# A change to a kernel

A Trainium2 kernel in raw Bass. Each change is traced through the code before it is run; then its result is given, and at the end why.

## The inputs

From the reference program:

~~~python
D_MODEL = 1024
BATCH = 1
SEQ = 1024
DEPTH = 1
CHUNK = 64
RET_HEADS = 8
RET_DQK = 64
RET_DV = 128
SB_HEADS = 8
SB_DH = 64
SB_BLOCK = 128
D_FF = 4 * D_MODEL
ROPE_BASE = 10000.0
EPS = 1e-6
RET_QK = RET_HEADS * RET_DQK
RET_V = RET_HEADS * RET_DV
SB_W = SB_HEADS * SB_DH
IN_SPLITS = (RET_QK, RET_QK, RET_V, RET_V, SB_W, SB_W, SB_W, D_MODEL, D_MODEL)
D_IN = 2 * RET_QK + 2 * RET_V + 3 * SB_W + 2 * D_MODEL
kernel_name = "hybrid_retention_stickbreaking_block"
_drawn_inputs = setup_inputs
def setup_inputs(seed: int = 0) -> dict:
    key = jax.random.key(seed)
    ks = jax.random.split(key, 18)
    nrm = jax.random.normal
    f32 = jnp.float32
    x = nrm(ks[0], (BATCH, SEQ, D_MODEL), f32)
    c = nrm(ks[1], (BATCH, D_MODEL), f32)
    offset = jax.random.randint(ks[2], (BATCH, 1), 0, 256, dtype=jnp.int32) * CHUNK
    positions = (offset + jnp.arange(SEQ, dtype=jnp.int32)[None, :]).astype(jnp.int32)
    ada_w = nrm(ks[3], (DEPTH, D_MODEL, 6 * D_MODEL), f32) * D_MODEL ** -0.5
    ada_b = 0.01 * nrm(ks[4], (DEPTH, 6 * D_MODEL), f32)
    pre_mix_g = 1.0 + 0.02 * nrm(ks[5], (DEPTH, D_MODEL), f32)
    post_mix_g = 1.0 + 0.02 * nrm(ks[6], (DEPTH, D_MODEL), f32)
    pre_ffn_g = 1.0 + 0.02 * nrm(ks[7], (DEPTH, D_MODEL), f32)
    post_ffn_g = 1.0 + 0.02 * nrm(ks[8], (DEPTH, D_MODEL), f32)
    w_in = nrm(ks[9], (DEPTH, D_MODEL, D_IN), f32) * D_MODEL ** -0.5
    ret_gn_g = 1.0 + 0.02 * nrm(ks[10], (DEPTH, RET_V), f32)
    w_ret_branch = nrm(ks[11], (DEPTH, RET_V, D_MODEL), f32) * RET_V ** -0.5
    w_sb_branch = nrm(ks[12], (DEPTH, SB_W, D_MODEL), f32) * SB_W ** -0.5
    w_out = nrm(ks[13], (DEPTH, D_MODEL, D_MODEL), f32) * D_MODEL ** -0.5
    w_ff1 = nrm(ks[14], (DEPTH, D_MODEL, D_FF), f32) * D_MODEL ** -0.5
    w_ff2 = nrm(ks[15], (DEPTH, D_FF, D_MODEL), f32) * D_FF ** -0.5
    return {"x": x, "c": c, "positions": positions, "ada_w": ada_w, "ada_b": ada_b,
            "pre_mix_g": pre_mix_g, "post_mix_g": post_mix_g, "pre_ffn_g": pre_ffn_g,
            "post_ffn_g": post_ffn_g, "w_in": w_in, "ret_gn_g": ret_gn_g,
            "w_ret_branch": w_ret_branch, "w_sb_branch": w_sb_branch, "w_out": w_out,
            "w_ff1": w_ff1, "w_ff2": w_ff2}
def setup_inputs(seed=0):
    import zlib
    import numpy as np
    out = dict(_drawn_inputs(seed))
    spreads = {}
    factors = {'ada_b': 3.199,
     'pre_mix_g': 3.441,
     'post_mix_g': 4.805,
     'pre_ffn_g': 53.121,
     'post_ffn_g': 81.11,
     'ret_gn_g': 60.729}
    for name, (base, spread) in spreads.items():
        noise = np.random.default_rng([zlib.crc32(name.encode()), seed]).standard_normal(out[name].shape)
        drawn = base * np.exp(spread * noise) if base else spread * noise
        out[name] = __import__('jax').numpy.asarray(drawn.astype(out[name].dtype))
    for name, factor in factors.items():
        out[name] = (out[name] * factor).astype(out[name].dtype)
    return out
~~~

## The kernel

This version passes the check below. Parts that the changes do not touch are left out, as marked.

~~~python
import math
from contextlib import ExitStack
import numpy as np
import concourse.bass as bass
from concourse import mybir
P = 128
D = 1024
S = 1024
T = S // P
KC = D // P
HALF = 512
CHUNK = 64
# ... lines 13 to 15 left out
IN_SPLITS = (512, 512, 1024, 1024, 512, 512, 512, D, D)
PIECE = 2048
RAW = PIECE // 2
# ... lines 19 to 35 stand in the diff
TL_MERGE = TL_RET + RET_G * RET_TILES
TL_OUT = TL_MERGE + MERGE_G * MERGE_TILES
TL_FF = TL_OUT + OUT_G * OUT_TILES
EA_STICK = 0
# ... lines 40 to 46 stand in the diff
EV_MERGE = EV_RET + 12 * RET_G
ADA_V = 8
RAW_STICK = 0
RAW_STICK_IT = 6
# ... lines 51 to 61 stand in the diff
FIRST_UNIT = tuple(k for k, u in enumerate(UNITS) if u[3])
LAST_UNIT = tuple(k for k, u in enumerate(UNITS) if u[1] == 0)
STICK_TILE = ([("q", 0, 0), ("k", 0, 0)] +
# ... lines 65 to 84 left out
TT = ((0, 0), (1, 0), (0, 1), (1, 1))
# ... lines 86 to 95 left out
FF_PLAIN = 2
Q1, Q2, Q6, Q7, Q5, Q4, Q3 = range(7)
O_R11, O_R12, O_S2, O_S3, O_S1, O_R22, O_S4 = range(7)
Q_WSLOT = (0, 1, 2, 3, 0, 1, 2)
Q_RING = (0, 1, 2, 0, 1, 2, 0)
# ... lines 101 to 104 left out
LAST_T = (4, 5, 6, 7, 0, 1, 2, 3)
SUM_SLOT = tuple((p + 1) % 3 for p in range(8))
# ... lines 107 to 110 left out
def w_unit(g):
    return FF_UNITS * FF_PLAIN + W_UNITS * (g - FF_PLAIN)
# ... lines 113 to 119 stand in the diff
RING_AT = (((2, 6), (0, 4)), ((6, 6), (4, 4)), ((6, 6), (4, 4)), ((6, 6), None))
# ... lines 121 to 126 stand in the diff
SUM_STORE = {f + n: (k, pair) for k, f in enumerate(SUM_FIRST) for n, pair in ((5, 0), (8, 1))}
class Steps:
    def __init__(self, eng, sem):
        self.eng, self.sem, self.n, self.add = eng, sem, 0, None
    def __call__(self, instruction):
        self.n += 1
        instruction.then_inc(self.sem, 1)
        self.eng.wait_ge(self.sem, self.n if self.add is None else self.add + self.n)
    def enter(self, it, per):
        self.add, self.first, self.per = it * per, self.n, per
    def leave(self, turns):
        assert self.n - self.first == self.per, (self.n - self.first, self.per)
        self.n, self.add = self.first + turns * self.per, None
def build_block(nc, x, wstream, ada, ada_rows, smalls, pos, ident, maskd, dprime, adab, postg, out, m1_dram, mods, x2_dram, ops, aops):
    f32, f32r, bf16, i32 = mybir.dt.float32, mybir.dt.float32r, mybir.dt.bfloat16, mybir.dt.int32
    ALU, ACT = mybir.AluOpType, mybir.ActivationFunctionType
    ds = bass.ds
    ctx = ExitStack()
    with ctx:
        def sem(name):
            return ctx.enter_context(nc.semaphore(name))
        def sb(name, shape, dt, c=ctx):
            return c.enter_context(nc.sbuf_tensor(name, shape, dt))
        w_hi = sb("w_hi", [P, 2, PIECE], f32r)
        with ExitStack() as c:
            w_val = sb("w_val", [P, 4, RAW], f32, c)
        w_lo = sb("w_lo", [P, 2, PIECE], f32r)
        raw = sb("raw", [P, 2, RAW], f32)
# ... lines 155 to 161 left out
        zero = sb("zero", [P, 1], f32)
        cosT = sb("cosT", [P, T, 32], f32)
        sinT = sb("sinT", [P, T, 32], f32)
# ... lines 165 to 170 stand in the diff
            hid = sb("hid", [P, 4, S], f32, c)
            w2 = sb("w2", [P, 4, RAW], f32, c)
            gtg2 = sb("gtg2", [P, D], f32, c)
            hs = sb("hs", [P, 2, HALF], f32, c)
            with ExitStack() as c2:
# ... lines 176 to 180 left out
        extra = sb("extra", [P, 2, 4, HALF], f32r)
# ... lines 182 to 218 left out
        with ExitStack() as c:
            r_hi = sb("r_hi", [P, KC, S], f32r, c)
            r_lo = sb("r_lo", [P, KC, S], f32r, c)
# ... lines 222 to 230 left out
            with ExitStack() as c2:
                m1 = sb("m1", [P, KC, S], f32, c2)
                gate = sb("gate", [P, 2, HALF], f32, c2)
# ... lines 234 to 244 left out
        w_hi4, w_lo4 = (w[:, :, :].rearrange("p a (b n) -> p (a b) n", b=2) for w in (w_hi, w_lo))
# ... lines 246 to 249 left out
        def sum_parts(k, n):
            slot, cols = SUM_SLOT[2 * k + n // 2], slice(n % 2 * HALF, (n % 2 + 1) * HALF)
# ... lines 252 to 266 left out
        ps = ctx.enter_context(nc.psum_tensor("ps", [P, 8, HALF], f32))
        pg = ps[:, 0:4, :]
        px = ps[:, 4:8, :]
        o_banks = ps[:, 3:5, 0:RET_DV]
        s_banks = ps[:, 5:7, 0:P]
        kv_bank = ps[:, 7, 0:2 * RET_DV]
        def chunk_bank(u):
# ... lines 274 to 283 stand in the diff
            return ps[:, n, :] if n < 2 else ps[:, 3, :] if n % 2 == 0 else ps[:, 7, :]
        def z_bank(x, w):
            return ps[:, x % 3, 0:w]
# ... lines 287 to 290 left out
        gemm_done = sem("gemm_done")
        ev_act, ev_dve = sem("ev_act"), sem("ev_dve")
# ... lines 293 to 306 left out
        ret_raw, rr_in = [sem("ret_raw0"), sem("ret_raw1")], [sem("rr_in_x"), sem("rr_in_a"), sem("rr_in_b")]
        ret_val, r_wsum, r_wph, r_whi, r_wlo, rot_part = sem("ret_val"), sem("r_wsum"), sem("r_wph"), sem("r_whi"), sem("r_wlo"), sem("rot_part")
        kdec_done, s_done, st_ready, kv_done = sem("kdec_done"), sem("s_done"), sem("st_ready"), sem("kv_done")
        state_done, o_done, o_copied = sem("state_done"), sem("o_done"), sem("o_copied")
# ... lines 311 to 316 stand in the diff
            sem("y_root"), sem("x2_root"), sem("x2_ready"), sem("x2_out"), sem("n2_x"), sem("n2_tr"), sem("n2_sc"), sem("n2_split"))
        ff_sq, ff_hi, ff_lo, ff_s = sem("ff_sq"), sem("ff_hi"), sem("ff_lo"), sem("ff_s")
# ... lines 319 to 327 left out
        def _(sp):
            def load(src, slot, after):
                if after is not None:
                    sp.wait_ge(*after)
                sp.dma_start(raw[:, slot, :], src).then_inc(raw_full[slot], 16)
# ... lines 333 to 388 left out
            for g in range(RET_G):
# ... lines 390 to 401 left out
                ret_load(1, g, BGB, r_wlo, 9 * g + 7)
                if g + 1 < RET_G:
                    ret_load(0, g + 1, B12, r_wlo, 9 * g + 8)
                    if g == 0:
                        sums_load(g + 1, 0, m1_out, 32)
                    sums_load(g + 1, 1, gemm_done, tl + 10)
# ... lines 408 to 414 stand in the diff
                         (w_split, 4 * n + 2 * slot - 2))
            def unit(g, j):
                return wstream[ds(2 * PC_FF + 8 * g + j, 1), :, :].rearrange("a p n -> (a p) n")
            def ff_second(g, b, after):
                sp.wait_ge(*after)
# ... lines 420 to 495 left out
        def _(pool):
            def piece(n, use, slot, free):
                if free is not None:
                    pool.wait_ge(gemm_done, free)
                for h in range(2):
                    part = slice(h * RAW, (h + 1) * RAW)
                    pool.wait_ge(raw_full[h], 16 * use)
                    nc.gpsimd.tensor_tensor(w_hi[:, slot, part], raw[:, h, :], zero[:, 0:1].broadcast_to([P, RAW]), ALU.add).then_inc(w_split, 1)
                    pool.wait_ge(w_split, 4 * n + 2 * h + 1)
                    nc.gpsimd.tensor_tensor(w_lo[:, slot, part], raw[:, h, :], w_hi[:, slot, part].bitcast(f32),
                                            ALU.subtract).then_inc(w_split, 1)
# ... lines 507 to 527 left out
            for g in range(RET_G):
# ... lines 529 to 540 left out
                pool.wait_ge(r_wsum, 4 * g + 1)
                ret_high(2 * g + 2, s1, w_val[:, s1, :])
                ret_low(s1, w_val[:, s1, :])
                pool.wait_ge(ret_raw[1], 16 * (5 * g + 2))
                ret_sum(raw[:, 0, :], raw[:, 1, :], raw[:, 0, :], ALU.subtract)
                if g:
                    pool.wait_ge(rnorm_done, 16 * g)
                pool.wait_ge(ret_raw[1], 16 * (5 * g + 3))
                ret_low(s2, raw[:, 1, :], r_whi, 7 * g + 1)
                pool.wait_ge(ret_val, 16 * (g + 1))
                pool.wait_ge(r_wsum, 4 * g + 2)
                ret_sum(w_val[:, s3, :], w_val[:, s3, :], raw[:, 0, :], ALU.add)
                pool.wait_ge(r_wsum, 4 * g + 3)
# ... lines 554 to 556 left out
                pool.wait_ge(r_wsum, 4 * g + 4)
                ret_low(s3, raw[:, 0, :])
                ret_low(s1, w_val[:, s1, :], r_whi, 7 * g + 4)
                pool.wait_ge(ret_raw[1], 16 * (5 * g + 4))
                ret_low(s2, raw[:, 1, :], r_whi, 7 * g + 5)
                pool.wait_ge(ret_raw[0], 16 * (2 * g + 2))
# ... lines 563 to 575 stand in the diff
                for h in range(2):
                    part = slice(h * RAW, (h + 1) * RAW)
                    pool.wait_ge(out_whi, 2 * (j - 5) + h + 1)
                    nc.gpsimd.tensor_tensor(w_lo[:, j % 2, part], raw[:, h, :], w_hi[:, j % 2, part].bitcast(f32),
# ... lines 580 to 582 left out
            def low(g, u, slot, src):
                pool.wait_ge(ff_whi, FF_UNITS * g + u + 1)
                add(w_lo4[:, slot, :], src, w_hi4[:, slot, :].bitcast(f32), ALU.subtract).then_inc(ff_wlo, 1)
# ... lines 586 to 698 left out
            w_low(FF_G - 1, 8, 0, b21)
            w_low(FF_G - 1, 9, 1, b12)
# ... lines 701 to 711 stand in the diff
                last.then_inc(sem, 1)
            def piece_T(n, slot, xh, xl, free, bank=lambda j: pg[:, j % 4, :], chunks=KC, cols=256, order=TT, after=None):
                pe.wait_ge(w_split, 4 * n + 4)
                for j, (m, th) in enumerate(order):
                    if free(j) is not None:
                        pe.wait_ge(*free(j))
                    tile(bank(j),
                         lambda k: tuple(w[:, slot, k * cols + m * P:k * cols + (m + 1) * P] for w in (w_hi, w_lo)),
                         lambda k: (xh[:, k, th * HALF:(th + 1) * HALF], xl[:, k, th * HALF:(th + 1) * HALF]),
                         chunks)
                    if after:
                        after(j)
            def piece_N(n, slot, xh, xl, free, chunks=KC, cols=256, after=None, tiles=range(T), bank=lambda t: pg[:, t % 4, 0:256], ready=None):
                pe.wait_ge(w_split, 4 * n + 4)
                for t in tiles:
                    if free(t) is not None:
                        pe.wait_ge(*free(t))
# ... lines 729 to 735 stand in the diff
            pe.wait_ge(masks_in, 32)
            pe.wait_ge(dve_own, 1)
# ... lines 738 to 774 left out
            def passes(outp, hi, lo, r_hi_, r_lo_, start, stop, skip=False):
                nc.tensor.matmul(outp, hi, r_hi_, start=start, stop=False, skip_group_check=skip)
                nc.tensor.matmul(outp, hi, r_lo_, start=False, stop=False, skip_group_check=skip)
                return nc.tensor.matmul(outp, lo, r_hi_, start=False, stop=stop, skip_group_check=skip)
# ... lines 779 to 898 left out
            def ret_group(g):
# ... lines 900 to 945 left out
                def g_steps(lo, hi):
                    for step in range(lo, hi):
                        (m, th), k = TT[step // KC], step % KC
                        out_ = pg[:, step // KC, :]
# ... lines 950 to 990 left out
            def r_transposed(g, u):
                th, h = divmod(u, 2)
                pe.wait_ge(rnorm_done, 16 * g + 8 * (th + 1))
                if u >= 2:
                    pe.wait_ge(r_gated, 4 * g + u - 1)
                for q in range(4):
                    last = nc.tensor.transpose(px[:, u % 2, q * P:(q + 1) * P],
                                               qk[:, 4 * th + q, h * P:(h + 1) * P], id_f[:, :])
# ... lines 999 to 1013 stand in the diff
                if u >= 4:
                    pe.wait_ge(n2_split, 2 * (u - 3))
                for q in range(4):
                    src = xb[:, q, c * P:(c + 1) * P] if th else x_lo[:, 2 * q + c // 4, (c % 4) * P:(c % 4 + 1) * P]
                    last = nc.tensor.transpose(px[:, u % 4, q * P:(q + 1) * P], src, id_f[:, :])
                last.then_inc(n2_tr, 1)
            for p in range(OUT_G):
                if p == 4:
                    pe.wait_ge(mix_lo, 10)
                def after(t):
                    idx = 4 * p + t % 4 - 24
                    if 0 <= idx < 4:
# ... lines 1026 to 1033 stand in the diff
                return tuple(w[:, slot, c * HALF:(c + 1) * HALF] for w in (w_hi4, w_lo4))
            def hidden_half(slot, c, t):
                return tuple(f[:, slot, c, t * P:(t + 1) * P] for f in (f_hi, f_lo))
            def ff_hidden(g, order):
                for j, (c, th) in enumerate(order):
                    pe.wait_ge(ff_wlo, FF_UNITS * g + c + 1)
                    if j >= 4 or isinstance(g, int) and g == 0:
                        pe.wait_ge(ev_act, EA_FF + 8 * g + j - 3)
                    else:
                        pe.wait_ge(ff_ev, FF_EVS * g - FF_EVS + E_P3 + j + 1)
                    tile(pg[:, j % 4, :],
                         lambda k: tuple(w[:, c, k * P:(k + 1) * P] for w in (w_hi4, w_lo4)),
                         lambda k: tuple(r_[:, k, th * HALF:(th + 1) * HALF] for r_ in (r_hi, r_lo)), KC,
                         ready=(lambda k: (n2_split, 4 * j + 2 * k + 2)) if isinstance(g, int) and g == 0 and j % 4 == 0 else None)
# ... lines 1048 to 1079 left out
            def hidden_product(g, q, banks, start, free):
                turn, slot = g - FF_PLAIN, Q_RING[q]
# ... lines 1082 to 1143 left out
        def _(act):
# ... lines 1145 to 1284 left out
            def ret_group(g):
# ... lines 1286 to 1314 left out
                for i in range(T):
                    act.wait_ge(qk_tr, 8 * g + i + 1)
                    nc.scalar.activation(qkT[:, i, :], px[:, i % 2, 0:256], ACT.Copy).then_inc(qkT_ready, 1)
# ... lines 1318 to 1321 left out
                for i in range(T):
                    act.wait_ge(o_done, 8 * g + i + 1)
                    nc.scalar.activation(qk[:, i, :].rearrange("p (h n) -> p h n", h=2),
                                         o_banks, ACT.Copy).then_inc(o_copied, 1)
# ... lines 1326 to 1329 left out
                for j in range(4):
                    act.wait_ge(gemm_done, tl + 14 + j + 1)
                    if j >= 2:
                        act.wait_ge(ev_dve, EV_RET + 12 * g + 8 + j - 1)
                    nc.scalar.activation(wide[:, j % 2, :], pg[:, j % 4, :], ACT.Sigmoid).then_inc(sig_done, 1)
            for g in range(RET_G):
# ... lines 1336 to 1351 stand in the diff
            act.dma_start(gtg1, halves(mods[0:1, :].broadcast_to([P, D]))).then_inc(rows_in, 16)
            act.dma_start(x_hi[:, 0:2, :], halves(adab[2:3, :].broadcast_to([P, D]))).then_inc(rows_in, 16)
            act.dma_start(x_hi[:, 2:4, :], halves(postg[0:1, :].broadcast_to([P, D]))).then_inc(rows_in, 16)
# ... lines 1355 to 1357 left out
            def root_mean_square(src, mean, root, sem, squares=scratch):
                own(nc.scalar.activation(squares, src, ACT.Square, scale=D ** -0.5, accum_out=mean))
                nc.scalar.activation(root, mean, ACT.Sqrt, bias=tiny[:, 91:92]).then_inc(sem, 1)
            def square_y(t):
                act.wait_ge(ev_act, EA_OUT + (16 if t < 4 else 29 + t - 4))
# ... lines 1363 to 1372 left out
            def out_high(j, h):
                act.wait_ge(raw_full[h], 16 * (RAW_OUT // 2 + j + 1))
                act.wait_ge(gemm_done, TL_OUT + OUT_TILES * (j - 1))
                nc.scalar.activation(w_hi[:, j % 2, h * RAW:(h + 1) * RAW], raw[:, h, :], ACT.Copy).then_inc(out_whi, 1)
            def ff_high(c):
                act.wait_ge(raw_full[c % 2], 16 * (RAW_FF // 2 + c // 2 + 1))
                act.wait_ge(gemm_done, TL_FF - 4 if c < 2 else TL_FF)
                nc.scalar.activation(w_hi4[:, c, :], raw[:, c % 2, :], ACT.Copy).then_inc(ff_whi, 1)
            act.wait_ge(cols_ready, 1)
            for e in range(OUT_TILES * OUT_G):
                p, q = divmod(e % 16, 4)
                idx = e - 16
                act.wait_ge(gemm_done, TL_OUT + e + 1)
                if e % 16 == 0:
                    act.wait_ge(mix_lo, 6 if e == 0 else 10)
                nc.scalar.activation(y[:, 4 * (e // 16) + q, p * 256:(p + 1) * 256], pg[:, e % 4, 0:256], ACT.Copy).then_inc(ev_act, 1)
                if idx == -1:
                    act.wait_ge(gtg_ready, 1)
                    for t in range(4, 7):
# ... lines 1392 to 1429 left out
            def sums_high(k):
                for n, ready in enumerate((5, 6, 6, 8)):
                    hi, _, value = sum_parts(k, n)
                    act.wait_ge(s_val, 12 * k + ready)
                    nc.scalar.activation(hi, value, ACT.Copy).then_inc(s_hi, 1)
            def ff_group(g):
                tl, first = TL_FF + FF_TILES * g, g == 0
# ... lines 1437 to 1600 left out
        def _(dve):
# ... lines 1602 to 1673 left out
            def a_sums(k, start, end):
                def step(n, out_, in0, in1, op, after=0):
                    if after:
                        dve.wait_ge(as_val, 12 * k + after)
                    V.tensor_tensor(out_, in0, in1, op).then_inc(as_val, 1)
                (h11, l11), (h21, l21), (h12, l12), (h22, l22) = (
                    tuple(a[:, c, th * HALF:(th + 1) * HALF].bitcast(f32) for a in (a_hi, a_lo))
                    for c, th in ((k, 0), (k, 1), (4 + k, 0), (4 + k, 1)))
                x2_, x3, x1, x4 = (as_f[:, n, :] for n in range(4))
                for n in range(start, end):
                    if n == 0:
                        if k:
                            dve.wait_ge(as_out, 64 * k)
                        step(1, x1, h11, l11, ALU.add)
                    elif n == 1:
                        step(2, x3, x1, h21, ALU.subtract, 1)
                    elif n == 2:
                        step(3, x3, x3, l21, ALU.subtract, 2)
                    elif n == 3:
                        step(4, x2_, h22, x3, ALU.subtract, 3)
                    elif n == 4:
                        step(5, x2_, x2_, l22, ALU.add, 4)
                    elif n == 5:
                        step(6, x1, x2_, x1, ALU.add, 5)
                    elif n == 6:
                        step(7, x4, h12, x2_, ALU.subtract)
                    elif n == 7:
                        step(8, x4, x4, l12, ALU.add, 7)
                    else:
                        dve.wait_ge(as_hi, 4 * k + n - 8 + 1)
                        step(n + 1, as_r[:, n - 8, :], as_f[:, n - 8, :], as_r[:, 4 + n % 2, :].bitcast(f32), ALU.subtract, 8 if n == 8 else 0)
# ... lines 1705 to 1774 left out
            def ret_group(g, sub, it):
# ... lines 1776 to 1856 left out
                for j in range(4):
                    m, th = TT[j]
                    dve.wait_ge(sig_done, 4 * g + j + 1)
                    V.scalar_tensor_tensor(gT[:, m, th * HALF:(th + 1) * HALF], pg[:, j % 4, :], sm[:, ds(C_GN + 2 * g + m, 1)],
                                           wide[:, j % 2, :], ALU.mult, ALU.mult).then_inc(ev_dve, 1)
                def low(u):
                    th, h = divmod(u, 2)
                    cols = slice(th * HALF, (th + 1) * HALF)
# ... lines 1865 to 1868 left out
                for u in range(4):
                    th, h = divmod(u, 2)
                    dve.wait_ge(r_tr, 4 * g + u + 1)
                    if u == 0:
                        dve.wait_ge(ev_dve, ev + 12)
                    if u >= 2:
                        dve.wait_ge(r_lo_done, 4 * g + u - 1)
                    V.tensor_tensor(wide[:, u % 2, :], px[:, u % 2, :], gT[:, h, th * HALF:(th + 1) * HALF], ALU.mult).then_inc(r_gated, 1)
# ... lines 1877 to 1880 left out
            with dve.Fori(0, RET_G // 2) as it:
                own.enter(it, 12)
# ... lines 1883 to 1898 stand in the diff
                for u in range(lo, hi):
                    c, cols = MIX[u]
                    dve.wait_ge(mix_hi, u + 1)
                    V.tensor_tensor(a_lo[:, c, cols], m1[:, c, cols], a_hi[:, c, cols].bitcast(f32), ALU.subtract).then_inc(mix_lo, 1)
            dve.wait_ge(cols_in, 32)
# ... lines 1904 to 1913 stand in the diff
            dve.wait_ge(gtg_ready, 1)
            def x_tile(t):
# ... lines 1916 to 1923 left out
            def norm_x2(t):
# ... lines 1925 to 1929 left out
                V.tensor_scalar(halves(xb[:, t - 4, :]) if t >= 4 else x_tile(t), halves(y[:, t, :]),
                                tiny[:, 40 + t:41 + t], None, ALU.mult).then_inc(n2_x, 1)
            def split_h2(u):
                th, c = divmod(u, KC)
                cols = slice(th * HALF, (th + 1) * HALF)
# ... lines 1935 to 1961 left out
            def times_gain(d):
                cols, t = slice(d * HALF, (d + 1) * HALF), LAST_T[-1]
# ... lines 1964 to 2136 left out
            def ff_last(g):
# ... lines 2138 to 2144 left out
                for n in range(16):
                    t, d = LAST_T[n // 2], n % 2
                    dst = y[:, t, d * HALF:(d + 1) * HALF]
# ... lines 2148 to 2162 left out
def weight_pieces(w_in, w_ret, w_sb, w_out, w_ff1, w_ff2):
    at = dict(zip(("qr", "kr", "vr", "gr", "qs", "ks", "vs", "ar", "as"), np.cumsum((0,) + IN_SPLITS[:-1])))
    def tall(w, *cols):
        block = np.concatenate([w[:, a:a + n] for a, n in cols], axis=1)
        return block.reshape(KC, P, 256).transpose(1, 0, 2).reshape(P, PIECE)
    def flat(w, row, col):
        return w[row:row + HALF, col:col + HALF].reshape(4, P, HALF).transpose(1, 0, 2).reshape(P, PIECE)
    ps = []
    for g in range(STICK_G):
        a, b = 256 * g, 256 * g + 128
        ps += [tall(w_in, (at["qs"] + a, 128), (at["ks"] + a, 128)), tall(w_in, (at["vs"] + a, 256)),
               tall(w_in, (at["qs"] + b, 128), (at["ks"] + b, 128))]
# ... lines 2175 to 2181 stand in the diff
            units = [w_ff1[:, a:a + P].reshape(KC, P, P).transpose(1, 0, 2).reshape(P, RAW) for a in range(512 * g, 512 * g + 512, P)]
        else:
            units = [w_ff1[k:k + HALF, a:a + 256].reshape(4, P, 256).transpose(1, 0, 2).reshape(P, RAW)
                     for k in (0, HALF) for a in (512 * g, 512 * g + 256)]
        units += [w_ff2[a:a + 256, d:d + HALF].reshape(2, P, HALF).transpose(1, 0, 2).reshape(P, RAW)
                  for a in (512 * g, 512 * g + 256) for d in (0, HALF)]
        ps += [np.concatenate(units[j:j + 2], axis=1) for j in range(0, 8, 2)]
# ... lines 2189 to 2194 stand in the diff
def decay_tables():
    lg = np.log1p(-(2.0 ** (-5.0 - np.arange(RET_HEADS))))
    n = np.arange(P)
    row = np.exp((n[:, None] + 1) * lg[None, :])
# ... lines 2199 to 2207 left out
def kernel(x, c, positions, ada_w, ada_b, pre_mix_g, post_mix_g, pre_ffn_g, post_ffn_g,
# ... lines 2209 to 2212 left out
    cols = lambda v: np.asarray(v).reshape(-1, P).T
# ... lines 2214 to 2236 left out
    args = [nc.dram_tensor(k, v.shape, mybir.dt.from_np(v.dtype), kind="ExternalInput").ap() for k, v in ins.items()]
    args.append(nc.dram_tensor("out", (S, D), mybir.dt.float32, kind="ExternalOutput").ap())
    for name, shape in (("m1_dram", (P, KC, S)), ("mods", (4, D)), ("x2_dram", (P, T, D)), ("ops", (7, P, 2, 4, HALF)),
                        ("aops", (4, P, 2, 4, HALF))):
        args.append(nc.dram_tensor(name, shape, mybir.dt.float32).ap())
# ... lines 2242 to 2244 left out
~~~

## The check

Each version is built for the chip and then run in the instruction-level simulator with its race detector on. The run must end, and the outputs must be finite and agree with the reference within bounds. A version can fail by a data race, a semaphore race, a deadlock, NaN or inf, wrong values, a read of memory that it has not written, or a refusal by the build. The simulator fills memory that was never written with NaN and refuses most reads of bytes that still belong to an earlier tile.

## Change 1, to the kernel above

~~~diff
--- before.py
+++ after.py
@@ -19,17 +19,19 @@
 STICK_G, STICK_TILES = 2, 16
 GATE_G, GATE_TILES = 2, 16
 RET_G, RET_TILES = 4, 18
-MERGE_G, MERGE_TILES = 4, 8
+MERGE_G, MERGE_TILES = 4, 4
+MERGE_ORDER = (2, 3, 0, 1)
 OUT_G, OUT_TILES = 8, 4
 FF_G, FF_TILES = 8, 36
 FF_UNITS, FF_PRODS, FF_EVS = 11, 7, 32
 PC_STICK = 0
 PC_GATE = PC_STICK + 3 * STICK_G
 PC_MERGE = PC_GATE + 3 * GATE_G
-PC_OUT = PC_MERGE + 2 * MERGE_G
+PC_OUT = PC_MERGE + MERGE_G
 PC_FF = PC_OUT + OUT_G
 PC_RET = PC_FF + 4 * FF_G
-PIECES = PC_RET + 3 * RET_G
+PC_AR = PC_RET + 3 * RET_G
+PIECES = PC_AR + 4
 TL_STICK = 1
 TL_GATE = TL_STICK + STICK_G * STICK_TILES
 TL_RET = TL_GATE + GATE_G * GATE_TILES
@@ -40,7 +42,7 @@
 EA_GATE = EA_STICK + 16 * STICK_G
 EA_RET = EA_GATE + 8 * GATE_G
 EA_MERGE = EA_RET + 8 * RET_G
-EA_OUT = EA_MERGE + 4 * MERGE_G
+EA_OUT = EA_MERGE
 EA_FF = EA_OUT + OUT_TILES * OUT_G
 EV_GATE = 0
 EV_RET = EV_GATE + 8 * GATE_G
@@ -51,11 +53,11 @@
 RAW_GATE = RAW_STICK + STICK_G * RAW_STICK_IT
 RAW_RET = RAW_GATE + 6 * GATE_G
 RAW_MERGE = RAW_RET
-RAW_OUT = RAW_MERGE + 4 * MERGE_G
+RAW_OUT = RAW_MERGE + 2 * MERGE_G
 RAW_FF = RAW_OUT + 2 * OUT_G
 C_C, C_PREMIX, C_PREFFN, C_ADAB, C_GN = 0, 8, 16, 24, 72
 C_KDEC, C_ROW2, C_ROW, C_CHUNK, C_FREQ, C_END = 80, 88, 96, 104, 108, 140
-MIX = [(c, slice(0, S)) for c in range(6)] + [(c, slice(th * HALF, (th + 1) * HALF)) for th in range(2) for c in (6, 7)]
+MIX = [(c, slice(0, S)) for c in (4, 5, 6, 7, 0, 1)] + [(c, slice(th * HALF, (th + 1) * HALF)) for th in range(2) for c in (2, 3)]
 UNITS = tuple(u for i in range(T) for u in ([(i, 0, i + 1, True)] if i < 4 else [(i, i - 3, i + 1, True), (i, 0, i - 3, False)]))
 N_UNITS = len(UNITS)
 ALL_UNITS = 4 * N_UNITS
@@ -113,7 +115,7 @@
 RX, RY, RZ = 6, 0, 2
 RET_PROD = (((0, 0), None, 0, RX, True), (None, 2, 1, RY, True), ((4, 0), None, 2, RZ, True), (None, 0, 0, RX, False),
             (None, 1, 3, RX, False), ((4, 1), None, 1, RZ, True), (None, 3, 2, RY, False))
-RET_SLOT = ((0, 1, 2, 3), (1, 2, 0, 3), (2, 0, 3, 1), (3, 0, 1, 2))
+RET_SLOT = ((0, 1, 2, 3), (1, 2, 0, 3), (2, 0, 3, 1), (0, 3, 2, 1))
 SUM_USE = (2, 0, 1, 3)
 RING_X, RING_A, RING_B = range(3)
 SUM_SLOTS = ((RING_X, RING_A, RING_B, RING_X), (RING_A, RING_B, RING_X, RING_A), (RING_B, RING_X, RING_A, RING_B), (RING_X, RING_A, RING_X, RING_A))
@@ -121,6 +123,16 @@
 def sum_turn(g, j):
     return sum(row.count(SUM_SLOTS[g][j]) for row in SUM_SLOTS[:g]) + SUM_SLOTS[g][:j + 1].count(SUM_SLOTS[g][j])
 B11, B21, B12, B22, BGA, BGB = range(6)
+A_P1, A_P2, A_P6, A_P7, A_P5, A_P4, A_P3 = range(7)
+V11, V12, V21, V22 = range(4)
+A_VALUE = (V11, V21, V12, V22, V12, V22, V22)
+A_STEPS = {A_P6: ((V11, "-"), (V22, "from")), A_P7: ((V12, "-"),), A_P5: ((V11, "-"),), A_P4: ((V12, "-"), (V11, "+"), (V21, "-"))}
+A_STEP_AT = {A_P6: 0, A_P7: 4, A_P5: 6, A_P4: 8}
+A_SUMMED = {A_P6: 3, A_P7: 5, A_P5: 7, A_P4: 13}
+A_RAW, A_SUM, A_PHI, A_WHI, A_WLO = (2 * RET_G, 5 * RET_G), 4 * RET_G, 2 * RET_G, 7 * RET_G, 9 * RET_G
+A_X, A_Z = (6, 7, 0, 1), (2, 3, 4, 5)
+A_BANKS = (A_X, A_Z, A_X, A_X, A_Z, A_X, A_Z)
+A_QUAD = ((0, 0), (1, 1), (0, 1), (1, 0))
 SUM_FIRST = (3, 12, 24, 37)
 SUM_PASSES = {f + n: (k, lo, lo + 2) for k, f in enumerate(SUM_FIRST) for n, lo in ((0, 0), (1, 2), (2, 4), (3, 6), (4, 8), (6, 10))}
 SUM_HIGH = {f + n: (k, pair) for k, f in enumerate(SUM_FIRST) for n, pair in ((4, 0), (6, 1))}
@@ -165,6 +177,9 @@
         with ExitStack() as c:
             a_hi = sb("a_hi", [P, KC, S], f32r, c)
             a_lo = sb("a_lo", [P, KC, S], f32r, c)
+        with ExitStack() as c:
+            ah_f = sb("ah_f", [P, KC, S], f32, c)
+            al_f = sb("al_f", [P, KC, S], f32, c)
         with ExitStack() as c:
             ada_s = sb("ada_s", [P, 2 * ADA_V, D], f32, c)
         with ExitStack() as c:
@@ -274,10 +289,10 @@
             return ps[:, 2 + u % 6 if u < 8 else 4 + (u - 8) % 3, :]
         def x_slot(i):
             return xs[:, (i + 4) % T, :]
-        def gate_bank(j):
-            return ps[:, (6, 7, 0, 1)[j], :]
-        def branch_bank(j):
-            return ps[:, (4, 5, 2, 3)[j], :]
+        def a_slot(n, h):
+            return 2 * ((n + 1) % 2) + h
+        def gated(c, th):
+            return (al_f if c < 4 else ah_f)[:, c % 4, th * HALF:(th + 1) * HALF]
         def ada_bank(v, hv):
             return px[0:1, (0, 2, 0, 0)[v] + hv, :]
         def tile_bank(n):
@@ -311,6 +326,8 @@
         rvar_ready, rroot_done, rnorm_done = sem("rvar_ready"), sem("rroot_done"), sem("rnorm_done")
         sig_done, r_tr, r_gated, r_hi_done, r_lo_done = (
             sem("sig_done"), sem("r_tr"), sem("r_gated"), sem("r_hi_done"), sem("r_lo_done"))
+        ar_val = [sem("ar_val0"), sem("ar_val1")]
+        ar_mm, ar_copy, ar_add, ar_sig = sem("ar_mm"), sem("ar_copy"), sem("ar_add"), sem("ar_sig")
         gl_mm, mix_hi, mix_lo = sem("gl_mm"), sem("mix_hi"), sem("mix_lo")
         rows_in, gtg_ready, x_in = sem("rows_in"), sem("gtg_ready"), [sem("x_in_lo"), sem("x_in_hi"), sem("x_in_last")]
         y_root, x2_root, x2_ready, x2_out, n2_x, n2_tr, n2_sc, n2_split = (
@@ -408,7 +425,41 @@
                     ret_load(1, g + 1, B11, r_wlo, 9 * g + 9)
                 if g + 2 < RET_G:
                     sums_load(g + 1, 2, gemm_done, tl + 14)
+            def a_value(n, *after):
+                sp.wait_ge(*after)
+                for h in range(2):
+                    sp.dma_start(w_val[:, a_slot(n, h), :], wstream[2 * (PC_AR + A_VALUE[n]) + h, :, :]).then_inc(ar_val[h], 16)
+            def a_raw(n, step):
+                last = A_STEP_AT[n] + 2 * step - 2
+                for h in range(2):
+                    if last >= 0:
+                        sp.wait_ge(r_wsum, A_SUM + last + h + 1)
+                    sp.dma_start(raw[:, h, :], wstream[2 * (PC_AR + A_STEPS[n][step][0]) + h, :, :]).then_inc(ret_raw[h], 16)
+            def a_sums(o, slot, *after):
+                sp.wait_ge(*after)
+                for part, a in enumerate((a_hi, a_lo)):
+                    dst = extra[:, part, :, :] if slot == 0 else a[:, 4:8, 0:HALF]
+                    sp.dma_start(dst.bitcast(f32), aops[o, :, part, :, :]).then_inc(rr_in[slot], 16)
             sp.wait_ge(r_wlo, 9 * RET_G)
+            a_value(A_P1, gemm_done, TL_MERGE - 4)
+            a_raw(A_P6, 0)
+            a_sums(0, 0, gemm_done, TL_MERGE - 4)
+            a_value(A_P2, gemm_done, TL_MERGE)
+            a_value(A_P6, ar_mm, 4)
+            a_raw(A_P6, 1)
+            a_raw(A_P7, 0)
+            a_value(A_P7, ar_mm, 8)
+            a_sums(1, 1, ar_mm, 8)
+            a_raw(A_P5, 0)
+            a_value(A_P5, ar_mm, 12)
+            a_sums(2, 0, ar_mm, 12)
+            a_raw(A_P4, 0)
+            a_value(A_P4, ar_mm, 16)
+            a_raw(A_P4, 1)
+            a_raw(A_P4, 2)
+            a_sums(3, 1, ar_mm, 16)
+            a_value(A_P3, ar_mm, 20)
+            sp.wait_ge(r_wsum, A_SUM + 14)
             with sp.Fori(PC_MERGE, PC_FF) as n:
                 for slot in range(2):
                     load(wstream[ds(2 * n + slot, 1), :, :].rearrange("a p n -> (a p) n"), slot,
@@ -563,13 +614,23 @@
                 ret_low(s0, raw[:, 0, :], r_whi, 7 * g + 6)
                 pool.wait_ge(ret_raw[1], 16 * (5 * g + 5))
                 ret_low(s3, raw[:, 1, :], r_whi, 7 * g + 7)
-            piece(PC_MERGE, RAW_MERGE // 2 + 1, 0, TL_MERGE - 4)
-            pool.wait_ge(rnorm_done, 16 * RET_G)
-            piece(PC_MERGE + 1, RAW_MERGE // 2 + 2, 1, TL_MERGE)
-            with pool.Fori(1, MERGE_G) as g:
-                for j, slot, free in ((0, 0, -4), (1, 1, 0)):
-                    piece(PC_MERGE + 2 * g + j, RAW_MERGE // 2 + 2 * g + j + 1, slot,
-                          TL_MERGE + MERGE_TILES * g + free)
+            def a_low(n, h):
+                slot = a_slot(n, h)
+                nc.gpsimd.tensor_tensor(w_lo4[:, slot, :], w_val[:, slot, :], w_hi4[:, slot, :].bitcast(f32), ALU.subtract).then_inc(r_wlo, 1)
+            for n in (A_P1, A_P2):
+                for h in range(2):
+                    pool.wait_ge(ar_val[h], 16 * (n + 1))
+                    nc.gpsimd.tensor_tensor(w_hi4[:, a_slot(n, h), :], w_val[:, a_slot(n, h), :], zero[:, 0:1].broadcast_to([P, RAW]), ALU.add).then_inc(r_wph, 1)
+                    pool.wait_ge(r_wph, A_PHI + 2 * n + h + 1)
+                    a_low(n, h)
+            for n in (A_P6, A_P7, A_P5, A_P4, A_P3):
+                for h in range(2):
+                    pool.wait_ge(r_whi, A_WHI + 2 * (n - A_P6) + h + 1)
+                    a_low(n, h)
+            for i in range(MERGE_G):
+                if i < 2:
+                    pool.wait_ge(ar_mm, 24 + 4 * i)
+                piece(PC_MERGE + i, RAW_MERGE // 2 + i + 1, i % 2, None if i < 2 else TL_MERGE + MERGE_TILES * (i - 1))
             for j in range(5):
                 piece(PC_OUT + j, RAW_OUT // 2 + j + 1, j % 2, TL_OUT + OUT_TILES * (j - 1))
             for j in range(5, OUT_G):
@@ -701,11 +762,11 @@
             w_low(FF_G - 1, 10, 2, b22)
         @block.tensor
         def _(pe):
-            def tile(outp, lhs, rhs, chunks, sem=gemm_done, ready=None):
+            def tile(outp, lhs, rhs, chunks, sem=gemm_done, ready=None, first=0):
                 for k in range(chunks):
                     if ready:
                         pe.wait_ge(*ready(k))
-                    (lh, ll), (rh, rl) = lhs(k), rhs(k)
+                    (lh, ll), (rh, rl) = lhs((k + first) % chunks), rhs((k + first) % chunks)
                     nc.tensor.matmul(outp, lh, rh, start=(k == 0), stop=False)
                     nc.tensor.matmul(outp, lh, rl, start=False, stop=False)
                     last = nc.tensor.matmul(outp, ll, rh, start=False, stop=(k == chunks - 1))
@@ -729,7 +790,7 @@
                     tile(bank(t),
                          lambda k: (xh[:, k, t * P:(t + 1) * P], xl[:, k, t * P:(t + 1) * P]),
                          lambda k: tuple(w[:, slot, k * cols:(k + 1) * cols] for w in (w_hi, w_lo)),
-                         chunks, ready=ready if t == tiles[0] else None)
+                         chunks, ready=ready if t == tiles[0] else None, first=4)
                     if after:
                         after(t)
             pe.sem_inc(gemm_done, 1)
@@ -999,15 +1060,40 @@
                 last.then_inc(r_tr, 1)
             for g in range(RET_G):
                 ret_group(g)
-            def last_r(j):
-                for u in ((0, 1), (2,), (3,), ())[j]:
-                    r_transposed(RET_G - 1, u)
-            piece_T(PC_MERGE, 0, a_hi, a_lo, lambda j: None if j < 2 else (ev_dve, EV_MERGE - 5 + j), bank=gate_bank, after=last_r)
+            def a_operand(n, k):
+                if n in (A_P6, A_P5):
+                    return tuple(extra[:, part, k, :] for part in range(2))
+                c, th = {A_P1: (0, 0), A_P4: (4, 1)}.get(n, (4, 0))
+                return tuple(a[:, c + k, th * HALF:(th + 1) * HALF] for a in (a_hi, a_lo))
+            def a_free(n, m):
+                if n == A_P1:
+                    return None if m < 2 else (ev_dve, EV_MERGE - 5 + m)
+                if n == A_P2:
+                    return (ev_dve, EV_MERGE - 1 + m) if m < 2 else (r_gated, 4 * RET_G - 3 + m)
+                return {A_P6: (ar_copy, m + 1), A_P7: (ar_copy, 4 + m + 1), A_P5: (ar_add, m + 1), A_P4: (ar_copy, 8 + m + 1), A_P3: (ar_add, 4 + m + 1)}[n]
+            for n in range(7):
+                start = n in (A_P1, A_P2, A_P5, A_P4)
+                if n in (A_P6, A_P7):
+                    pe.wait_ge(rr_in[n - A_P6], 32 * 7)
+                if n in (A_P5, A_P3):
+                    pe.wait_ge(rr_in[0 if n == A_P5 else 1], 32 * 8)
+                for m in range(4):
+                    h, out_ = m // 2, ps[:, A_BANKS[n][m], :]
+                    if m % 2 == 0:
+                        pe.wait_ge(r_wlo, A_WLO + 2 * n + h + 1)
+                    if a_free(n, m) is not None:
+                        pe.wait_ge(*a_free(n, m))
+                    for k in range(4):
+                        wh, wl = (w[:, a_slot(n, h), k * 256 + m % 2 * P:k * 256 + (m % 2 + 1) * P] for w in (w_hi4, w_lo4))
+                        last = passes(out_, wh, wl, *a_operand(n, k), start and k == 0, k == 3, not start)
+                    last.then_inc(ar_mm, 1)
+                    for u in {(A_P1, 0): (0, 1), (A_P1, 2): (2,), (A_P1, 3): (3,)}.get((n, m), ()):
+                        r_transposed(RET_G - 1, u)
             pe.wait_ge(r_lo_done, 4 * RET_G)
-            piece_T(PC_MERGE + 1, 1, r_hi, r_lo, lambda j: None if j < 2 else (ev_dve, EV_MERGE - 3 + j), bank=branch_bank)
-            with pe.Fori(1, MERGE_G) as g:
-                piece_T(PC_MERGE + 2 * g, 0, a_hi, a_lo, lambda j: (ev_act, EA_MERGE + 4 * g - 3 + j), bank=gate_bank)
-                piece_T(PC_MERGE + 2 * g + 1, 1, r_hi, r_lo, lambda j: (ev_dve, EV_MERGE + 4 * g - 3 + j), bank=branch_bank)
+            for i in range(MERGE_G):
+                piece_T(PC_MERGE + i, i % 2, r_hi, r_lo,
+                        lambda j: (ar_add, 8 + 4 * i + j + 1) if i < 2 else (ev_dve, EV_MERGE + 4 * (i - 2) + j + 1),
+                        bank=lambda j: ps[:, (A_X, A_Z)[i % 2][j], :])
             def h2_transposed(u):
                 th, c = divmod(u, KC)
                 pe.wait_ge(n2_x, 4 * (th + 1))
@@ -1026,8 +1112,7 @@
                         h2_transposed(2 * idx)
                         h2_transposed(2 * idx + 1)
                 piece_N(PC_OUT + p, p % 2, a_hi, a_lo,
-                        lambda t: (ev_act, EA_OUT + 4 * p + t % 4 - 3) if p else (ev_act, EA_MERGE + 4 * MERGE_G - 1 + t) if t < 2
-                        else (ev_dve, EV_MERGE + 4 * MERGE_G - 3 + t),
+                        lambda t: (ev_act, EA_OUT + 4 * p + t % 4 - 3) if p else (ev_dve, EV_MERGE + 11 + t),
                         after=after, tiles=range(4 * (p // 4), 4 * (p // 4) + 4),
                         ready=(lambda k: (mix_lo, k + 1)) if p == 0 else None)
             def weight_half(slot, c):
@@ -1336,16 +1421,37 @@
                 ret_group(g)
             for u in range(4):
                 r_high(RET_G - 1, u)
+            def a_high(n, h):
+                act.wait_ge(*((ar_val[h], 16 * (n + 1)) if n == A_P3 else (r_wsum, A_SUM + A_SUMMED[n] + h)))
+                nc.scalar.activation(w_hi4[:, a_slot(n, h), :], w_val[:, a_slot(n, h), :], ACT.Copy).then_inc(r_whi, 1)
+            def a_copy(n, c, th):
+                for m in range(4):
+                    act.wait_ge(ar_mm, 4 if n == A_P1 else 4 * n + m + 1)
+                    nc.scalar.activation(gated(c + m, th), ps[:, A_X[m], :], ACT.Copy).then_inc(ar_copy, 1)
+            def a_sigmoid(q):
+                fh, th = A_QUAD[q]
+                for m in range(4):
+                    act.wait_ge(ar_add, 4 * q + m + 1)
+                    nc.scalar.activation(gated(4 * fh + m, th), gated(4 * fh + m, th), ACT.Sigmoid).then_inc(ar_sig, 1)
+            a_copy(A_P1, 0, 0)
+            a_high(A_P6, 0)
+            a_high(A_P6, 1)
+            a_high(A_P7, 0)
+            a_high(A_P7, 1)
+            a_copy(A_P6, 4, 0)
+            a_sigmoid(0)
+            a_high(A_P5, 0)
+            a_high(A_P5, 1)
+            a_copy(A_P7, 0, 1)
             act.wait_ge(r_lo_done, 4 * RET_G)
             act.dma_start(m1[:, :, :], m1_dram[:, :, :]).then_inc(m1_in, 16)
-            with act.Fori(0, MERGE_G) as g:
-                for j in range(4):
-                    act.wait_ge(gemm_done, TL_MERGE + MERGE_TILES * g + j + 1)
-                    act.wait_ge(gl_mm, 4 * g + j + 1)
-                    nc.scalar.activation(gate[:, j % 2, :], gate_bank(j), ACT.Sigmoid).then_inc(ev_act, 1)
-            act.wait_ge(gemm_done, TL_MERGE + MERGE_TILES * (MERGE_G - 1) + 4)
+            for n in (A_P4, A_P3):
+                for h in range(2):
+                    a_high(n, h)
+            for q in range(1, 4):
+                a_sigmoid(q)
             for u, (c, cols) in enumerate(MIX):
-                act.wait_ge(gl_mm, 2 + (12 if u < 6 else 14 if u < 8 else 16))
+                act.wait_ge(gl_mm, 2 + (4 * (u // 2 + 1) if u < 6 else 14 if u < 8 else 16))
                 nc.scalar.activation(a_hi[:, c, cols], m1[:, c, cols], ACT.Copy).then_inc(mix_hi, 1)
             act.wait_ge(gemm_done, TL_OUT)
             xv = x.rearrange("(t p) d -> p t d", p=P)
@@ -1883,16 +1989,38 @@
                 for sub in range(2):
                     ret_group(2 * it + sub, sub, it)
             own.leave(RET_G // 2)
-            def merge(g, after=None):
+            def a_step(n, step):
+                src, how = A_STEPS[n][step]
+                done = A_STEP_AT[n] + 2 * step
+                turn = sum(len(A_STEPS[q]) for q in A_STEPS if q < n) + step
+                for h in range(2):
+                    value = w_val[:, a_slot(n, h), :]
+                    dve.wait_ge(ret_raw[h], 16 * (A_RAW[h] + turn + 1))
+                    if step == 0:
+                        dve.wait_ge(ar_val[h], 16 * (n + 1))
+                    else:
+                        dve.wait_ge(r_wsum, A_SUM + done - 2 + h + 1)
+                    if how == "from":
+                        V.tensor_tensor(value, raw[:, h, :], value, ALU.subtract).then_inc(r_wsum, 1)
+                    else:
+                        V.tensor_tensor(value, value, raw[:, h, :], ALU.add if how == "+" else ALU.subtract).then_inc(r_wsum, 1)
+            def a_add(q, m):
+                fh, th = A_QUAD[q]
+                dst = gated(4 * fh + m, th)
+                n = (A_P2, A_P5, A_P4, A_P3)[q]
+                dve.wait_ge(ar_mm, 4 * n + m + 1)
+                dve.wait_ge(ar_copy, (m + 1, 8 + m + 1, 8 + m + 1, 4 + m + 1)[q])
+                V.tensor_tensor(dst, gated(m, 1) if q == 1 else dst, ps[:, A_BANKS[n][m], :], ALU.subtract if q == 2 else ALU.add).then_inc(ar_add, 1)
+            def merge(i, after=None):
+                g = MERGE_ORDER[i]
                 for j in range(4):
                     m, th = TT[j]
-                    cols = slice(th * HALF, (th + 1) * HALF)
-                    dst = m1[:, 2 * g + m, cols] if isinstance(g, int) else m1[:, ds(2 * g + m, 1), cols].rearrange("p a n -> p (a n)")
-                    dve.wait_ge(gemm_done, TL_MERGE + MERGE_TILES * g + 4 + j + 1)
-                    dve.wait_ge(ev_act, EA_MERGE + 4 * g + j + 1)
-                    V.tensor_tensor(gate[:, j % 2, :], branch_bank(j), gate[:, j % 2, :], ALU.mult).then_inc(ev_dve, 1)
-                    dve.wait_ge(ev_dve, EV_MERGE + 4 * g + j + 1)
-                    V.tensor_tensor(dst, dst, gate[:, j % 2, :], ALU.add).then_inc(gl_mm, 1)
+                    c, cols = 2 * g + m, slice(th * HALF, (th + 1) * HALF)
+                    dve.wait_ge(gemm_done, TL_MERGE + MERGE_TILES * i + j + 1)
+                    dve.wait_ge(ar_sig, 4 * A_QUAD.index((c // 4, th)) + c % 4 + 1)
+                    V.tensor_tensor(gated(c, th), ps[:, (A_X, A_Z)[i % 2][j], :], gated(c, th), ALU.mult).then_inc(ev_dve, 1)
+                    dve.wait_ge(ev_dve, EV_MERGE + 4 * i + j + 1)
+                    V.tensor_tensor(m1[:, c, cols], m1[:, c, cols], gated(c, th), ALU.add).then_inc(gl_mm, 1)
                     if after:
                         after(j)
             def split_mixed(lo, hi):
@@ -1904,10 +2032,25 @@
             own(V.tensor_tensor(scale2[:, :], scale2[:, :], sm[:, C_ADAB + 32:C_ADAB + 40], ALU.add))
             own(V.scalar_tensor_tensor(scale2[:, :], scale2[:, :], 1.0, sm[:, C_PREFFN:C_PREFFN + KC], ALU.add, ALU.mult))
             V.tensor_tensor(shift2[:, :], shift2[:, :], sm[:, C_ADAB + 24:C_ADAB + 32], ALU.add).then_inc(cols_ready, 1)
+            a_step(A_P6, 0)
+            a_step(A_P6, 1)
+            for m in range(4):
+                a_add(0, m)
+            a_step(A_P7, 0)
+            a_step(A_P5, 0)
+            for step in range(3):
+                a_step(A_P4, step)
+                a_add(1, step)
+            a_add(1, 3)
+            for q in (2, 3):
+                for m in range(4):
+                    a_add(q, m)
             dve.wait_ge(m1_in, 16)
-            with dve.Fori(0, MERGE_G - 1) as g:
-                merge(g)
-            merge(MERGE_G - 1, lambda j: split_mixed(*((0, 0), (0, 4), (4, 8), (8, 10))[j]))
+            for i in range(MERGE_G - 1):
+                merge(i)
+                if i:
+                    split_mixed(2 * i - 2, 2 * i)
+            merge(MERGE_G - 1, lambda j: split_mixed(*((4, 4), (4, 6), (6, 8), (8, 10))[j]))
             dve.wait_ge(rows_in, 48)
             own(V.tensor_tensor(gtg1, gtg1, x_hi[:, 0:2, :], ALU.add))
             V.tensor_tensor(gtg1, gtg1, x_hi[:, 2:4, :], ALU.mult).then_inc(gtg_ready, 1)
@@ -2175,7 +2318,7 @@
     for g in range(GATE_G):
         ps += [tall(w_in, (at["as"] + 512 * g + 256 * j, 256)) for j in range(2)] + [flat(w_sb, 0, 512 * g)]
     for g in range(MERGE_G):
-        ps += [tall(w_in, (at["ar"] + 256 * g, 256)), tall(w_ret, (256 * g, 256))]
+        ps.append(tall(w_ret, (256 * MERGE_ORDER[g], 256)))
     ps += [tall(w_out, (256 * g, 256)) for g in range(4)] * 2
     for g in range(FF_G):
         if g < FF_PLAIN:
@@ -2189,6 +2332,10 @@
     for g in range(RET_G):
         ps += [tall(w_in, (at["qr"] + 128 * g, 128), (at["kr"] + 128 * g, 128)),
                tall(w_in, (at["vr"] + 256 * g, 256)), tall(w_in, (at["gr"] + 256 * g, 256))]
+    for k in (0, HALF):
+        for f in (0, HALF):
+            units = [w_in[k:k + HALF, at["ar"] + f + 256 * h:at["ar"] + f + 256 * h + 256].reshape(4, P, 256).transpose(1, 0, 2).reshape(P, RAW) for h in range(2)]
+            ps.append(np.concatenate(units, axis=1))
     assert len(ps) == PIECES
     w = np.stack(ps).reshape(PIECES, P, 2, RAW).transpose(0, 2, 1, 3)
     return np.ascontiguousarray(w.reshape(2 * PIECES, P, RAW))
~~~

### Trace

1. Hunks in order.
 - Constants: four MERGE pieces of 4 tiles, `MERGE_ORDER`, four new pieces at `PC_AR`, `EA_OUT = EA_MERGE`, `MIX` reordered, `RET_SLOT[3]` now (0,3,2,1), and tables `A_*`.
 - Buffers: `ah_f`/`al_f` over the bytes of `a_hi`/`a_lo`; helpers `a_slot`, `gated`; semaphores `ar_val[0..1]`, `ar_mm`, `ar_copy`, `ar_add`, `ar_sig`.
 - SP: `a_value`, `a_raw`, `a_sums`. Pool: `a_low`, four pieces. PE: `first=4` in `piece_N`, seven products, four merges. ACT: `a_high`, `a_copy`, `a_sigmoid`. DVE: `a_step`, `a_add`, new `merge`. Host: piece lists.

2. Algebra. `a_sums` on DVE puts S2, S3, S1, S4 in slots 0..3 of `as_f`. `A_STEPS` gives P6 = V22-(V12-V11), P7 = V22-V12, P5 = V12-V11, P4 = V22-V12+V11-V21. The host appends V11, V12, V21, V22, matching `V11, V12, V21, V22 = range(4)`. In the X banks P1, then P6, then P7 accumulate to U2 and U3; Z holds P2, then P5, then P5+P3. `a_add` forms P1+P2, U3+P5, U3-P4 and U2+P5+P3. This is Winograd's form, so no wrong value arises here.

3. PSUM. Is any bank overwritten early? P1 uses banks 6,7,0,1. Banks 0,1 wait `EV_MERGE-3` and `-2`, the DVE reads of gate tiles j=0,1. P2 on 2,3 waits `EV_MERGE-1`, `EV_MERGE`; on 4,5 it waits `r_gated` 15 and 16, the reads of transposes u=2,3. P6 waits `ar_copy` 1..4, P7 5..8, P4 9..12; P5 waits `ar_add` 1..4, P3 5..8. The unstarted products have each bank to themselves, and the Trainium skill's page on PSUM says an unstarted matmul adds where the bit is set, which P1 and P5 set. Merges 0 and 1 wait `ar_add` 9..16; merges 2 and 3 wait the previous reader's `ev_dve`. OUT t=0..3 wait `EV_MERGE+11..14`: banks 0,1 from merge 2, banks 2,3 from merge 3. Closed by those counts.

4. Weight slots. `a_slot` gives P1 2,3; P2 0,1; P6 2,3; P7 0,1; P5 2,3; P4 0,1; P3 2,3. With `RET_SLOT[3]` the last gate halves sit in s0=0 and s3=1, so 2,3 are free at `TL_MERGE-4` and 0,1 at `TL_MERGE`, the two waits used. Group 2 to 3 now maps slots (s1,s2,s0,s3), the same mapping as group 0 to 1. Pieces 0 and 1 wait `ar_mm` 24 and 28, after P4 and P3. `w_val` is under `w_lo`, and `a_low` subtracts element by element in place.

5. Operand overlays. `a_copy(A_P1)` writes `al_f[:,0:4,0:512]` only after `ar_mm` 4, so all of P1 has read `a_lo` there. S3 lands in `a[:,4:8,0:512]` after `ar_mm` 8 and S4 after 16. Ring X and ring A each had 6 earlier turns in `SUM_SLOTS`, so `32 * 7` and `32 * 8` fit.

6. Counters. `r_wsum` starts at 16; P6 gives 1..4, P7 5,6, P5 7,8, P4 9..14, as `A_SUMMED` 3,5,7,13 needs. `ret_raw` starts at 8 and 20 turns. `r_whi` starts at 28, in the order P6, P7, P5, P4, P3 on both ACT and Pool. `gl_mm` waits 6, 10, 14, 16, 18 hold once its two starting counts, which the old gate waits imply, are included.

7. Does the crossed order of ACT and DVE deadlock? ACT does `a_high(A_P7)` before `a_copy(A_P6)`. P7's sum needs `ar_val` 64, issued at `ar_mm` 8, which needs P2 only. `a_high(A_P5)` needs P6 done, which needs only P1's copies. DVE's `a_add(1,0)` needs `ar_mm` 17 and `ar_copy` 9, neither waiting on P4. No cycle.

8. Now `ar_val`. One semaphore per half serves all seven loads. SP runs:
`a_value(A_P1, gemm_done, TL_MERGE - 4)`, `a_raw(A_P6, 0)`, `a_sums(0, 0, ...)`, `a_value(A_P2, gemm_done, TL_MERGE)`, `a_value(A_P6, ar_mm, 4)`.
Pool waits `ar_val[h], 16 * (n + 1)`: 16 for P1, 32 for P2.
Must P1's load have landed before P2's is issued? P2's gate is `gemm_done` at `TL_MERGE`, raised by the last four gate tiles of the retention group. Those read the retention weights, whose lows SP already awaited at `r_wlo, 9 * RET_G`; none needs P1's load. `a_raw(A_P6, 0)` has `last = -2` and waits nothing. So both loads may be in flight on `ar_val[0]`, and likewise on `ar_val[1]`.

9. Could queue order save this? Both come from SP. The Trainium skill's page on DMA says that a transfer's engines finish independently, that issue order is not completion order, and that two DMAs in flight sharing one semaphore can meet an intermediate wait with the later one's increments. Wait 16 for P1 can be met by a mix of P1's and P2's increments. Pool would then read `w_val[2]` or `w_val[3]` while P1's DMA still writes it.

10. P2 against P6: P6 is issued at `ar_mm` 4, which is P1's four tiles. Those need only `r_wlo` 37 and 38, not P2's load. So wait 32 can also be met partly by P6's increments.

11. Later pairs. `a_raw(A_P6, 1)` waits `A_SUM + 1 + h`, and that DVE sum waited `ar_val` 48, so P6 landed before P7's load. P7 precedes P5 through `A_SUM+5`, P5 precedes P4's successor loads through `A_SUM+7`, and P4 precedes P3 through `A_SUM+9`. Only P4's own issue needs care: `a_value(A_P4, ar_mm, 16)` follows `a_raw(A_P4, 0)`, which waited P5's sums. These close; P1/P2/P6 lack such a wait.

12. Merge tail. `mix_hi` on chunks 4..7 writes outside `gated`; chunks 0..3 follow the merges that consume their overlays, as `gl_mm` orders. PE's rotation with `first=4` reads 4..7,0..3, matching `MIX`. ACT's `mix_lo, 6 if e == 0` now leaves chunks 2,3 of the second half unread; whether `y` shares bytes with `m1` depends on lines left out, so no verdict rests on it.

13. Ranking. Algebra, banks, slots and deadlock checks close. The open fault is the wait on `ar_val[h]` for P1, met first, with the same fault for P2. The hazard is independent of values; a detector that takes one queue's completions as ordered would let it through. The forecast is a semaphore race.

Verdict before the run: it fails with a semaphore race (chance of passing: 30 in 100).

### Result

The version failed with a semaphore race.

~~~text
SemaphoreRace: SP (I-299) increments semaphore 195:ar_val0 from 16 to 32 and is not ordered after Pool (I-855)'s wait for it >= 16, which can be met by SP (I-291) (incremented it to 16) and also by this update: on hardware the wait may pass after either.
~~~

## Trying a fix

Steps 8 to 10 found it: SP's I-299 is P2's load and I-291 is P1's on `ar_val0`; Pool's I-855 waits for 16. Each load must wait for its predecessor, on both halves. Step 12's `mix_lo` 6 likely lets `y` overwrite unread `m1` chunks 2 and 3.

~~~diff
--- before.py
+++ after.py
@@ -134,4 +134,5 @@
 A_BANKS = (A_X, A_Z, A_X, A_X, A_Z, A_X, A_Z)
 A_QUAD = ((0, 0), (1, 1), (0, 1), (1, 0))
+A_LOADS = (A_P1, A_P2, A_P6, A_P7, A_P5, A_P4, A_P3)
 SUM_FIRST = (3, 12, 24, 37)
 SUM_PASSES = {f + n: (k, lo, lo + 2) for k, f in enumerate(SUM_FIRST) for n, lo in ((0, 0), (1, 2), (2, 4), (3, 6), (4, 8), (6, 10))}
@@ -429,4 +430,6 @@
                 sp.wait_ge(*after)
                 for h in range(2):
+                    if n:
+                        sp.wait_ge(ar_val[h], 16 * A_LOADS.index(n))
                     sp.dma_start(w_val[:, a_slot(n, h), :], wstream[2 * (PC_AR + A_VALUE[n]) + h, :, :]).then_inc(ar_val[h], 16)
             def a_raw(n, step):
@@ -1491,5 +1494,5 @@
                 act.wait_ge(gemm_done, TL_OUT + e + 1)
                 if e % 16 == 0:
-                    act.wait_ge(mix_lo, 6 if e == 0 else 10)
+                    act.wait_ge(mix_lo, 10)
                 nc.scalar.activation(y[:, 4 * (e // 16) + q, p * 256:(p + 1) * 256], pg[:, e % 4, 0:256], ACT.Copy).then_inc(ev_act, 1)
                 if idx == -1:
~~~

Every increment of `ar_val[h]` now follows the full count of the load before it, so no wait can be met by a later load. The loads need nothing that SP issues afterwards, so no cycle arises. `mix_lo` 10 needs only merges and `mix_hi`, both ahead of the output tiles. The main risk is a further fault in left-out lines that this race hid. Chance of passing: 77 in 100.

The patched version passed the check.

The patched version passed; it was not run on a chip. The waits cure the `ar_val` race and give up overlapping P1's load with P2's, and P2's with P6's. For P7 onward they repeat orders that `a_raw` already forced. The `mix_lo` edit guesses at left-out lines, and no run tested it alone. "unread `m1` chunks 2 and 3" is too wide: tile `e` = 0 already implies `mix_lo` 8, leaving only their second halves. `y`'s tiles 0 and 1 now wait for the last splits.

## Why change 1 failed

An increment that a wait did not count is safe when ordered after that wait, or after the increments it counted; the first loads had neither order. Before the change, the `ar` weight pieces came through `load`, whose `w_split` wait is met only after Pool has passed its wait for the earlier data. The Trainium skill's page on DMA gives the harm: a chip could pass early and read stale `w_val`; no run here shows that harm.

The trace in hindsight. The forecast of a semaphore race was right. Steps 8 and 9 decided it. Step 10's P2 and P6 pair is sound by the code but not named in the message; the patch orders it too. Its "need only `r_wlo` 37 and 38" is too strong, since P1's third and fourth tiles also wait for `ev_dve`; none of that needs P2's load.

Step 7 is false where it says `ar_mm` 8 "needs P2 only": count 8 also needs P1's four tiles, and SP reaches P7's load only after waiting for `r_wsum` 17 to 20. P6 "needs only P1's copies" is false too: it also needs `r_wlo` 41 and 42 and `rr_in[0]` at 224. The finding of no cycle survives.

Step 6's "two starting counts" and step 12's doubt about `y` rest on left-out lines; the failing run settles neither. The old gate waits that step 6 names force only one count from elsewhere. The `gl_mm` waits before `mix_hi`, up to 18 in the passing kernel before the change and in the patched version, against the sixteen raises of `merge`, force two. The patched version's `mix_lo` 10 before the first write of `y` answers step 12's doubt.

To carry over. When a change puts several DMA loads on one semaphore with rising wait values, check for each wait that every load it does not count is ordered after that wait, or after the increments that it counts, for instance because the issuer waited for their full count; a gate on unrelated work, here `gemm_done`, does not give that order.
